# A change to a kernel

A Trainium2 kernel in Tile. Each change is traced through the code before it is run; then its result is given, and at the end why.

## The inputs

From the reference program:

~~~python
D_MODEL = 1024
BATCH = 1
SEQ = 1024
DEPTH = 2
DEC_BATCH = 1
DEC_SEQ = 32
PAST_LEN = 256
CHUNK = 64
N_MIXERS = 2
N_RET_LAYERS = (DEPTH + 1) // 2
N_GLA_LAYERS = DEPTH // 2
RET_HEADS = 4
RET_DK = D_MODEL // RET_HEADS
RET_DV = 2 * D_MODEL // RET_HEADS
RET_QK = RET_HEADS * RET_DK
RET_V = RET_HEADS * RET_DV
ROPE_BASE = 10000.0
GLA_HEADS = 4
GLA_DK = D_MODEL // 2 // GLA_HEADS
GLA_DV = D_MODEL // GLA_HEADS
GLA_QK = GLA_HEADS * GLA_DK
GLA_V = GLA_HEADS * GLA_DV
GLA_GATE_RANK = 16
GLA_TAU = 16.0
D_FF = 2816
CONV_W = 3
EPS = 1e-6
kernel_name = "hybrid_retention_gla_convffn_step"
_drawn_inputs = setup_inputs
def setup_inputs(seed: int = 0) -> dict:
    key = jax.random.key(seed)
    ks = jax.random.split(key, 24)
    nrm = lambda k, shape, s: jax.random.normal(k, shape, dtype=jnp.float32) * s
    D = D_MODEL
    return {
        "x_prompt": nrm(ks[0], (BATCH, SEQ, D), 1.0),
        "x_sample": nrm(ks[1], (DEC_BATCH, DEC_SEQ, D), 1.0),
        "state_ret": nrm(ks[2], (N_RET_LAYERS, DEC_BATCH, RET_HEADS, RET_DK, RET_DV), 0.5),
        "state_gla": nrm(ks[3], (N_GLA_LAYERS, DEC_BATCH, GLA_HEADS, GLA_DK, GLA_DV), 0.5),
        "cache_conv": nrm(ks[4], (DEPTH, DEC_BATCH, CONV_W - 1, 2 * D_FF), 1.0),
        "norm_mix": 1.0 + nrm(ks[5], (DEPTH, D), 0.02),
        "norm_ffn": 1.0 + nrm(ks[6], (DEPTH, D), 0.02),
        "norm_final": 1.0 + nrm(ks[7], (D,), 0.02),
        "ret_w_in": nrm(ks[8], (N_RET_LAYERS, D, 2 * RET_QK + 2 * RET_V), D ** -0.5),
        "ret_gn_g": 1.0 + nrm(ks[9], (N_RET_LAYERS, RET_HEADS, RET_DV), 0.02),
        "ret_w_out": nrm(ks[10], (N_RET_LAYERS, RET_V, D), RET_V ** -0.5),
        "gla_w_in": nrm(ks[11], (N_GLA_LAYERS, D, 2 * GLA_QK + 2 * GLA_V + GLA_GATE_RANK), D ** -0.5),
        "gla_w_a2": nrm(ks[12], (N_GLA_LAYERS, GLA_GATE_RANK, GLA_QK), GLA_GATE_RANK ** -0.5),
        "gla_b_a": nrm(ks[13], (N_GLA_LAYERS, GLA_QK), 0.01),
        "gla_norm_g": 1.0 + nrm(ks[14], (N_GLA_LAYERS, GLA_HEADS, GLA_DV), 0.02),
        "gla_w_out": nrm(ks[15], (N_GLA_LAYERS, GLA_V, D), GLA_V ** -0.5),
        "ffn_w_up": nrm(ks[16], (DEPTH, D, 2 * D_FF), D ** -0.5),
        "ffn_conv_w": nrm(ks[17], (DEPTH, CONV_W, 2 * D_FF), CONV_W ** -0.5),
        "ffn_conv_b": nrm(ks[18], (DEPTH, 2 * D_FF), 0.01),
        "ffn_w_down": nrm(ks[19], (DEPTH, D_FF, D), D_FF ** -0.5),
    }
def setup_inputs(seed=0):
    import zlib
    import numpy as np
    out = dict(_drawn_inputs(seed))
    spreads = {}
    factors = {'norm_final': 2.859,
     'ret_gn_g': 3.52,
     'gla_b_a': 8.0,
     'gla_norm_g': 6.459,
     'ffn_conv_b': 5.482}
    for name, (base, spread) in spreads.items():
        noise = np.random.default_rng([zlib.crc32(name.encode()), seed]).standard_normal(out[name].shape)
        drawn = base * np.exp(spread * noise) if base else spread * noise
        out[name] = __import__('jax').numpy.asarray(drawn.astype(out[name].dtype))
    for name, factor in factors.items():
        out[name] = (out[name] * factor).astype(out[name].dtype)
    return out
~~~

## The kernel

This version passes the check below. Parts that the changes do not touch are left out, as marked.

~~~python
from contextlib import ExitStack
import numpy as np
import concourse.bass as bass
import concourse.tile as tile
from concourse import mybir
from concourse._compat import with_exitstack
F32 = mybir.dt.float32
F32R = mybir.dt.float32r
U32 = mybir.dt.uint32
AF = mybir.ActivationFunctionType
ALU = mybir.AluOpType
PSUM = bass.MemoryType.PSUM
P = 128
# ... lines 14 to 16 left out
TS = 32
# ... lines 18 to 23 left out
RH, RDK, RDV = 4, 256, 512
GH, GDK, GDV = 4, 128, 256
# ... lines 26 to 42 left out
def trunk_kernel(ctx: ExitStack, tc: tile.TileContext, io):
    nc = tc.nc
    V, S, G, PE = nc.vector, nc.scalar, nc.gpsimd, nc.tensor
    def pool(name, bufs=1, **kw):
# ... lines 47 to 70 left out
    def uid():
        cnt[0] += 1
        return cnt[0]
# ... lines 74 to 128 left out
    def split_x(idx, src, kt, c0, n, after=None):
# ... lines 130 to 145 left out
        V.tensor_tensor(t_, r_, r_, op=ALU.mult)
        V.scalar_tensor_tensor(t_, t_, -0.5, m_, op0=ALU.mult, op1=ALU.mult)
        return V.scalar_tensor_tensor(r_, t_, 1.5, r_, op0=ALU.add, op1=ALU.mult)
    def rms_a(c, ps):
        i = uid()
        ss = [R[:, t0:t0 + L] for _, t0, L in minors(c)]
        if c == 2:
            ss[2] = nps[0].tile([P, 384], F32, tag="sq", name=f"sr{i}", bufs=sqb[0])[:, :P]
            G.tensor_copy(ss[2].rearrange("p (j t) -> p j t", j=4),
                          R[:, TP:T].unsqueeze(1).to_broadcast([P, 4, TS]))
        for m in range(3):
            PE.matmul(ps[:, m:m + 1], ss[m], ones[:, 0:1], start=True, stop=True)
        tm = nps[0].tile([P, 2, 3], F32, tag="tm", name=f"tm{i}", bufs=2)
        m_, t_ = tm[:, 0], tm[:, 1]
        r_ = rc[:, 3 * c:3 * c + 3]
        V.tensor_scalar(m_, ps[:, 0:3], 1.0 / D, EPS, op0=ALU.mult, op1=ALU.add)
        for ins in (S.activation(t_, m_, AF.Ln), S.activation(r_, t_, AF.Exp, scale=-0.5)):
            order(ins, table[0])
        return r_, t_, m_
    def newton(r_, t_, m_):
        V.tensor_tensor(t_, r_, r_, op=ALU.mult)
        V.scalar_tensor_tensor(t_, t_, -0.5, m_, op0=ALU.mult, op1=ALU.mult)
        return V.scalar_tensor_tensor(r_, t_, 1.5, r_, op0=ALU.add, op1=ALU.mult)
    def rms_b(c, ps):
        c0, n = CM[c]
        for m, (o, _, L) in enumerate(minors(c)):
# ... lines 172 to 183 left out
    def rms_row(ss, c0, n, ps, after=None, join=False):
# ... lines 185 to 213 left out
    def sample_x(pl):
        xs = pl.tile([P, KT, P], F32R, tag="xs", name=f"xs{uid()}")
        for j in range(4):
            S.copy(xs[:, :, j * TS:j * TS + TS], (xh if j < 3 else xl)[:, :, TP:T].bitcast(F32))
        return xs
    def value_rows(ps, w, t0, xs, x):
        for kt in range(KT):
# ... lines 221 to 227 left out
            if kt:
                PE.matmul(ps[:3 * TS], xs[:, kt, 0:3 * TS], lo, start=False, stop=False)
            PE.matmul(ps, xs[:, kt], hi, start=kt == 0, stop=kt == KT - 1)
            if kt == 0:
                PE.matmul(ps[:3 * TS], xs[:, kt, 0:3 * TS], lo, start=False, stop=False)
    def stack_left(dst, src, scale):
        a, b, c, d = [dst[j:j + TS] for j in range(0, P, TS)]
        S.activation(a, src, AF.Copy, scale=scale)
        V.scalar_tensor_tensor(b, src, scale, a.bitcast(F32), op0=ALU.mult, op1=ALU.subtract)
        S.activation(c, src, AF.Copy, scale=scale)
        S.activation(d, src, AF.Copy, scale=scale)
    def stack_v(dst, ps, r_):
        l = slice(2 * TS, 3 * TS)
# ... lines 241 to 243 left out
        V.scalar_tensor_tensor(dst[l], ps[l], r_[l], dst[l].bitcast(F32), op0=ALU.mult, op1=ALU.subtract)
# ... lines 245 to 251 left out
    def x_sums(X, x1, x2, plain=True, spare=None):
        lo, hi = slice(0, 4), slice(4, 8)
        b11, b21, b12, b22 = x1[:, lo], x1[:, hi], x2 and x2[:, lo], x2 and x2[:, hi]
        def split(o, v):
            def run():
                x_cast[0] = S.copy(X[o][:, 0], v)
                return V.tensor_tensor(X[o][:, 1], v, X[o][:, 0].bitcast(F32), op=ALU.subtract)
# ... lines 259 to 270 left out
    def seven(X, wsrc, sm, snap_room, begin, put, first):
# ... lines 272 to 275 left out
        def weight_steps(f, behind, mixed, late):
# ... lines 277 to 293 left out
            def tile(name):
                for n in names[len(tiles):names.index(name) + 1]:
                    tiles[n] = w_tile(f"{n}{uid()}")
                return tiles[name]
# ... lines 298 to 305 left out
            if late is True:
# ... lines 307 to 316 left out
            if late is True:
# ... lines 318 to 320 left out
            if mixed is not None or late is True:
                s2 = split(rg, "ws")
                last_r[0], wsl_last[0] = cast[0], split_last[0]
                if late is True:
# ... lines 325 to 329 left out
            if mixed is None and late is not True:
                s2 = split(rg, "ws")
            W[f].update({6: (s2[0][:, a], s2[1][:, a]), 3: (s2[0][:, b], s2[1][:, b]), 4: (v[:, a], v[:, b])})
            if late == "wt":
# ... lines 334 to 344 left out
        def product(f, s, i, after):
# ... lines 346 to 353 left out
            if bank not in d:
                d[bank] = sm("pu")
            ps = d[bank][:, :TH]
            wh, wl = W[f][m]
            x = X[s][m]
# ... lines 359 to 400 left out
        w2r = raw_tile("w2r")[:32, :GH * GDK]
        nc.sync.dma_start(w2r, io["w2s"])
        S.copy(wa[:, :, 0:16], war)
        V.tensor_tensor(wa[:, :, 16:32], war, wa[:, :, 0:16].bitcast(F32), op=ALU.subtract)
        S.copy(w2s[0:32], w2r)
        S.copy(w2s[32:64], w2r)
        V.tensor_tensor(w2s[64:96], w2r, w2s[0:32].bitcast(F32), op=ALU.subtract)
    def gla_masks(gp):
        ba = gp.tile([P, GH], F32, tag="ba", name="ba")
        smask = gp.tile([P, 384], F32, tag="smask", name="smask")
        dmask = gp.tile([P, P], F32, tag="dmask", name="dmask")
        lmask = gp.tile([P, 4, P // 2], U32, tag="lmask", name="lmask")
        gk.extend([ba, smask, dmask, lmask])
        for c_, name in ((ba, "ba"), (smask, "smask"), (dmask, "dmask"), (lmask, "lmask")):
            nc.sync.dma_start(c_, io[name])
    def retention():
        es = ExitStack()
        qkp = es.enter_context(pool("qkp"))
        XP = XA.rearrange("p (c f j k t) -> p c f j k t", c=4, f=2, j=2, k=4)
        def x_at(j, kt, t0):
# ... lines 421 to 424 left out
        cs = es.enter_context(pool("cs", side="right")).tile([P, 2 * T], F32, tag="cs", name="cs")
# ... lines 426 to 433 left out
        pp = es.enter_context(pool("rps", space=PSUM))
        rb = es.enter_context(pool("rb", side="right"))
        ra = es.enter_context(pool("ra", side="right"))
        rg = es.enter_context(pool("rg", side="right"))
        rp = es.enter_context(pool("rp", side="right"))
        turn = dict.fromkeys("svo", 0)
        def bank(kind, name):
            turn[kind] ^= 1
            return pp.tile([P, 512], F32, tag=kind + str(turn[kind]), name=name)
        for kind in ("s1", "pj", "v1", "o0", "o1", "v0", "s0"):
            pp.tile([P, 1 + (kind == "pj"), 512], F32, tag=kind, name=f"first_{kind}")
# ... lines 445 to 454 left out
        def value_weights(h, after=(None, None)):
# ... lines 456 to 460 left out
        for h in range(RH):
# ... lines 462 to 464 left out
            qs = rp.tile([P, 2, 2, TS], F32, tag="qs", name=f"qs{uid()}", bufs=2)
            def before(m):
                i = uid()
                t0 = m * P
                L = P if m < 8 else TS
# ... lines 470 to 496 left out
                else:
                    pl = ra.tile([P, P], F32R, tag="pl", name=f"pl{i}", bufs=2)
                    S.copy(ph, pm)
                    V.tensor_tensor(pl, pm, ph.bitcast(F32), op=ALU.subtract)
# ... lines 501 to 511 left out
                if not samp and m % 2:
                    G.tensor_copy(qs[:, :, :, 8 * c:8 * c + 8], qk[c][:, :, :, TH - 8:TH])
# ... lines 514 to 535 left out
                if m == 2 and h == 0:
                    for j in range(4):
                        for f in range(2):
                            S.copy(xs[:, 4 * f:4 * f + 4, j * TS:j * TS + TS].rearrange("p k (c t) -> p k c t", c=4),
                                   XP[:, :, f, j // 3, :, TH - 8:TH].rearrange("p c k t -> p k c t").bitcast(F32))
                return (m, i, t0, L, samp, li, s_in, sg, kept, qv, off, ph, None if samp else pl, kh,
                        None if samp else kl, vh, None if samp else vl)
            def output(ctx):
                nonlocal last_root, last_on
                m, i, t0, L, samp, li, s_in, sg, kept, qv, off, ph, pl, kh, kl, vh, vl = ctx
# ... lines 546 to 554 left out
                po = bank("o", f"po{i}")
                if cross:
                    for d in range(2):
                        PE.matmul(po[:L], qh[:, d, :L], sh[:, d], start=d == 0, stop=False)
                        PE.matmul(po[:L], ql[:, d, :L], sh[:, d], start=False, stop=False)
                        PE.matmul(po[:L], qh[:, d, :L], sl[:, d], start=False, stop=False)
                if samp:
                    PE.matmul(po[:L], ph[:, :L], vh, start=False, stop=True)
                else:
                    PE.matmul(po, ph, vh, start=not cross, stop=False)
                    PE.matmul(po, pl, vh, start=False, stop=False)
                    PE.matmul(po, ph, vl, start=False, stop=True)
# ... lines 567 to 569 left out
                st6 = V.bn_stats(bs[:L], po[:L])
# ... lines 571 to 583 left out
                last_on = S.activation(on[:L], po[:L], AF.Identity, scale=ab[:L, 2:3], bias=ab[:L, 3:4])
                def norm(sm, after=None, i=i, on=on, L=L, t0=t0, h=h, sg=sg, kept=kept):
# ... lines 586 to 592 left out
                    ot = on.rearrange("p (e t) -> p e t", e=4)
                    gated = V.tensor_tensor(ot[:, :, :L], pt[:, :, :L], sg, op=ALU.mult)
                    if after is not None:
                        order(gated, after)
                    cast = S.copy(hl[:, :, 0, :L], ot[:, :, :L])
                    V.tensor_tensor(hl[:, :, 1, :L], ot[:, :, :L], hl[:, :, 0, :L].bitcast(F32), op=ALU.subtract)
# ... lines 599 to 607 left out
            def update(ctx, after=None):
                nonlocal st
                m, i, t0, L, samp, li, s_in, sg, kept, qv, off, ph, pl, kh, kl, vh, vl = ctx
                old = s_in if samp else st
                pu = pp.tile([P, 2, RDV], F32, tag="pj", name=f"pu{i}")
                if samp:
                    for d in range(2):
                        PE.matmul(pu[:, d], kh[:, d], vh, start=True, stop=True)
                else:
                    for d in range(2):
                        PE.matmul(pu[:, d], kh[:, d], vh, start=True, stop=False)
                        PE.matmul(pu[:, d], kl[:, d], vh, start=False, stop=False)
                        PE.matmul(pu[:, d], kh[:, d], vl, start=False, stop=True)
# ... lines 621 to 649 left out
    def ret_in(XP, qk_tile, cs, decays):
        es = ExitStack()
        cos, sin = cs[:, :T], cs[:, T:]
        pp = es.enter_context(pool("rin", space=PSUM))
        gp = es.enter_context(pool("rgp", side="right"))
        XC = es.enter_context(pool("xc", side="right")).tile([P, 24 * TH], F32R, tag="XC", name="XC")
        AR = es.enter_context(pool("ari", side="right")).tile([P, 24 * TH], F32, tag="ARi", name="ARi")
        ln_exp_table(None)
        def sm(name):
            return pp.tile([P, 512], F32, tag="ps", name=f"{name}{uid()}", bufs=8)
# ... lines 660 to 663 left out
        X = [{1: XP[:, 2 * s, 0], 2: XP[:, 2 * s, 1], 5: XP[:, 2 * s + 1, 0], 3: XP[:, 2 * s + 1, 1]}
# ... lines 665 to 669 left out
        room = rooms(u=(AR, [0, 8 * TH, 12 * TH], 4 * TH), sn=(AR, [o * TH for o in (4, 5, 6, 7, 16, 17)], TH),
# ... lines 671 to 707 left out
        def row(c, xms, after, behind=None):
# ... lines 709 to 728 left out
        def parts(c, after=None):
# ... lines 730 to 780 left out
        def store(f, s):
            u = U.pop((f, s))
            j, h = units[f]
            if j != "g":
                rotate(u.rearrange("p j c t -> p j (c t)"), room("ts").rearrange("p (j t) -> p j t", j=2),
                       2 * s, 2 * TH)
                for c in range(2):
                    nc.sync.dma_start(io["scr_q"][h - 1, 2 * s + c, :, j], u[:, :, c])
                return
            order(silu(u), last_r[0])
            for d in range(2):
                S.activation(u[:, d], u[:, d], AF.Copy, scale=gn[:, 2 * h + d:2 * h + d + 1])
                dst = io["scr_sg"][2 * h + d]
                for t0, o, n in ((2 * s * 256, 0, 256), (TP + 2 * s * 8, 256, 8)):
                    nc.sync.dma_start(dst[:, t0:t0 + 2 * n].rearrange("p (c t) -> p c t", c=2),
                                      u[:, d, :, o:o + n])
        def refill(s):
            nc.gpsimd.dma_start(XP[:, 2 * s + 1, 0], io["scr_x5"][s])
        weight_sums, product, weight_steps = seven(X, wsrc, sm, lambda: room("sn"), begin, put, {})
# ... lines 800 to 810 left out
        nc.sync.dma_start(xms[:TS], io["xM_s"])
# ... lines 812 to 820 left out
        plain(1, 0, after=mm)
# ... lines 822 to 827 left out
        before = end[0]
# ... lines 829 to 833 left out
        gn = const("rgn", [P, 16], pl=gp)
# ... lines 835 to 838 left out
        plain(1, 2, after=mm)
# ... lines 840 to 844 left out
        more(1, es.enter_context(pool("xd", side="right")).tile([P, 24 * TH], F32R, tag="XD", name="XD"))
# ... lines 846 to 854 left out
        for _, s, k in sorted(seq):
# ... lines 856 to 867 left out
            if (f, s, i) == (0, 1, 4):
                next(second, None)
                last_r[0] = snap_after[0] = split_cast[0]
                store(0, 0)
# ... lines 872 to 875 left out
            if i == 6 and (f or s):
                store(f, s)
            if s == 1 and i in (2, 5) and f and turns:
                c, j = turns.pop(0)
                ts = room("ts")[:, :2 * TH].rearrange("p (j t) -> p j t", j=2)
# ... lines 881 to 886 left out
        es.close()
        return qk0
    def gla(closers):
        wa, w2s, asb, ba, smask, dmask, lmask = gk
        es = ExitStack()
        g1 = es.enter_context(pool("g1"))
        pp = es.enter_context(pool("gps", space=PSUM))
        def t384(pl, tag, dt=F32, bufs=2, w=384):
            return pl.tile([P, w], dt, tag=tag, name=f"{tag}_{uid()}", bufs=bufs)
        wq, wk, features, masked, first_mask, second_mask, last_k = {}, {}, [], [None], [None], [None], [None]
        def groups_of(c):
            return [(0, 3, P)] if c < 2 else [(0, 2, P), (2, 3, TS)]
        def qk_products(h, c, between=None):
            c0, n = CM[c]
            if c == 0:
                wq[h] = weights("w_gqk", h, 0, after=(None, masked[0]))
                wk[h] = weights("w_gqk", h, 1, after=(None, masked[0]))
            pq = t384(pp, "pj", w=512)
# ... lines 905 to 907 left out
            pk = t384(pp, "pj", w=512)
            last_k[0] = proj(pk[:, :n], wk[h], c0, n)
            return pq, pk
        def qk_out(c, ps):
            c0, n = CM[c]
            q = t384(g1, "q")
            V.tensor_tensor(q[:, :n], ps[0][:, :n], R[:, c0:c0 + n], op=ALU.mult)
            k = t384(g1, "k")
# ... lines 916 to 918 left out
        def gate(h, c):
            c0, n = CM[c]
            pz = t384(pp, "pj", w=512)
# ... lines 922 to 924 left out
            t1 = t384(g1, "t1", bufs=1)
            S.activation(t1[:, :n], pz[:, :n], AF.Abs, bias=ba[:, h:h + 1])
            t2 = t384(g1, "t2", bufs=1)
# ... lines 928 to 931 left out
            b = t384(g1, "b")
# ... lines 933 to 940 left out
        def weigh(h, c, bqk):
            b, q, k = bqk
            c0, n = CM[c]
            X = {}
            for s in LEVELS:
# ... lines 946 to 948 left out
                x = t384(g1, f"x{s}")
                dv = xv = x[:, :ncol].rearrange("p (m s) -> p m s", s=2 * s)
                G.tensor_tensor(dv, bv, bv[:, :, s - 1:s].to_broadcast([P, nblk, 2 * s]), op=ALU.subtract)
# ... lines 952 to 955 left out
                for ins in (V.tensor_tensor(xv[:, :, :s], dv[:, :, :s], kq[:, :, :s], op=ALU.mult),
                            V.tensor_tensor(xv[:, :, s:], dv[:, :, s:], qq[:, :, s:], op=ALU.mult)):
                    if masked[0] is not None:
                        order(ins, masked[0])
                    elif s <= 16:
                        order(ins, features[2])
                X[s] = x
            e = t384(g1, "e", bufs=1)
            expln(e[:, :n], b[:, :n], AF.Exp, scale=1.0 / TAU)
            ins = V.tensor_tensor(e[:, :n], e[:, :n], q[:, :n], op=ALU.mult)
            order(ins, features[2] if masked[0] is None else masked[0])
            qh = t384(g2, "qh", F32R, 2)
            ql = t384(g2, "ql", F32R, 2)
            S.copy(qh[:, :n], e[:, :n])
            ins = V.tensor_tensor(ql[:, :n], e[:, :n], qh[:, :n].bitcast(F32), op=ALU.subtract)
            if masked[0] is not None:
                order(ins, masked[0])
            eL = g2.tile([P, 3], F32, tag="eL", name=f"eL{uid()}", bufs=2)
            kd = t384(g1, "kd", bufs=1)
            for mi, (o, t0, L) in enumerate(minors(c)):
                G.tensor_tensor(kd[:, o:o + L], b[:, o:o + L],
                                b[:, o + L - 1:o + L].to_broadcast([P, L]), op=ALU.subtract)
                expln(eL[:, mi:mi + 1], b[:, o + L - 1:o + L], AF.Exp, scale=1.0 / TAU)
            expln(kd[:, :n], kd[:, :n], AF.Exp, scale=-1.0 / TAU)
            V.tensor_tensor(kd[:, :n], kd[:, :n], k[:, :n], op=ALU.mult)
            return q, k, X, qh, ql, kd, eL
        def scores(h, c, w):
# ... lines 983 to 992 stand in the diff
                            continue
                        for b in range(a, a + s, TS):
                            e = min(b + TS, a + s)
                            PE.matmul(pa[b:e, mi, a + s:a + 2 * s], X[s][:, o + b:o + e],
                                      X[s][:, o + a + s:o + a + 2 * s], start=True, stop=True)
            A = t384(g1, "A", bufs=1)
            Av = A.rearrange("p (m i) -> p m i", i=P)
            for m0, m1, L in groups:
# ... lines 1001 to 1014 stand in the diff
                        masked[0] = V.copy_predicated(
                            Av[:L, m0:m1, :L].rearrange("p m (b t) -> p m b t", t=2 * s)[:, :, :, s:],
                            lmask[:L, li, :L // 2].rearrange("p (b t) -> p b t", t=s).unsqueeze(1).to_broadcast(
                                [L, M, B, s]),
# ... lines 1019 to 1025 stand in the diff
                                  for t in ("Ah", "Al", "kh", "kl")]
            for m0, m1, L in groups:
                if L == TS:
                    stack_left(Ahv[:, m0, :L], Av[:L, m0, :L], 1.0)
                    stack_left(khv[:, m0], pkt[:L, m0], 1.0)
                    continue
                S.copy(Ahv[:L, m0:m1, :L], Av[:L, m0:m1, :L])
                V.tensor_tensor(Alv[:L, m0:m1, :L], Av[:L, m0:m1, :L], Ahv[:L, m0:m1, :L].bitcast(F32),
                                op=ALU.subtract)
                S.copy(khv[:L, m0:m1], pkt[:L, m0:m1])
                V.tensor_tensor(klv[:L, m0:m1], pkt[:L, m0:m1], khv[:L, m0:m1].bitcast(F32),
# ... lines 1037 to 1040 left out
        def mix(h, c, u, late):
# ... lines 1042 to 1050 left out
            if (h, c) == units[-1]:
                oraw = w_tile(f"oraw{uid()}").bitcast(F32)[:, :3 * GDV].rearrange(
                    "p (m e) -> p m e", m=3)
            else:
                oraw = g2.tile([P, 3, GDV], F32, tag="oraw", name=f"oraw{uid()}", bufs=2)
            ss = g2.tile([P, 3, 4], F32, tag="gss", name=f"gss{uid()}", bufs=2)
            vs = {}
            def split_state(st, tag):
                sh = g2.tile([P, GDV], F32R, tag=f"gSh{tag}", name=f"gSh{uid()}", bufs=1 if tag else 2)
                sl = g2.tile([P, GDV], F32R, tag=f"gSl{tag}", name=f"gSl{uid()}", bufs=1)
                S.copy(sh, st)
                V.tensor_tensor(sl, st, sh.bitcast(F32), op=ALU.subtract)
                return sh, sl
            if c == 2:
                st = g2.tile([P, GDV], F32, tag="gSi", name=f"gS{uid()}")
                nc.sync.dma_start(st, io["state_gla"][h])
                s_in = st, *split_state(st, "i")
# ... lines 1068 to 1074 stand in the diff
                value_rows(pv, wpart, t0, xs, lambda j, kt, t: (xl if j else xh)[:, kt, t:t + P])
                vh = g2.tile([P, GDV], F32R, tag="vh", name=f"vh{uid()}", bufs=3)
                if t0 >= TP:
                    stack_v(vh, pv, rc[:, 8:9])
                    vs[mi] = vh, None
                    return
                vl = g2.tile([P, GDV], F32R, tag="vl", name=f"vl{uid()}", bufs=3)
                S.activation(vh, pv, AF.Copy, scale=rc[:, m:m + 1])
                V.scalar_tensor_tensor(vl, pv, rc[:, m:m + 1], vh.bitcast(F32),
                                       op0=ALU.mult, op1=ALU.subtract)
                vs[mi] = vh, vl
            def attend(mi):
                o, t0, L = mins[mi]
                vh, vl = vs[mi]
                samp = t0 >= TP
                st = s_in[0] if samp else state[h]
# ... lines 1091 to 1097 stand in the diff
                    PE.matmul(pu, kh[:, mi], vh, start=True, stop=False)
                    PE.matmul(pu, kl[:, mi], vh, start=False, stop=False)
                    PE.matmul(pu, kh[:, mi], vl, start=False, stop=True)
                sn = g2.tile([P, GDV], F32, tag="gS", name=f"gS{uid()}", bufs=2)
                if cross:
                    V.scalar_tensor_tensor(sn, st, eL[:, mi:mi + 1], pu, op0=ALU.mult, op1=ALU.add)
                else:
                    S.copy(sn, pu)
                state[h] = sn
# ... lines 1107 to 1113 stand in the diff
                    PE.matmul(po, Ah[:, mi], vh, start=True, stop=False)
                    PE.matmul(po, Al[:, mi], vh, start=False, stop=False)
                    PE.matmul(po, Ah[:, mi], vl, start=False, stop=not cross)
                if cross:
                    PE.matmul(po[:L], qh[:, o:o + L], sh, start=False, stop=False)
                    PE.matmul(po[:L], ql[:, o:o + L], sh, start=False, stop=False)
                    PE.matmul(po[:L], qh[:, o:o + L], sl, start=False, stop=True)
# ... lines 1121 to 1128 stand in the diff
            def finish():
                attend(2)
            def scaled():
                for m0, m1, L in groups:
                    m_ = ss[:L, m0:m1, 1]
                    r_ = ss[:L, m0:m1, 2]
                    t_ = ss[:L, m0:m1, 3]
                    ins = V.tensor_scalar(m_, ss[:L, m0:m1, 0], 1.0 / GDV, EPS, op0=ALU.mult, op1=ALU.add)
                    if (h, c) != units[-1]:
                        order(ins, first_mask[0])
                    expln(t_, m_, AF.Ln)
                    expln(r_, t_, AF.Exp, scale=-0.5)
                    V.tensor_tensor(t_, r_, r_, op=ALU.mult)
                    V.scalar_tensor_tensor(t_, t_, -0.5, m_, op0=ALU.mult, op1=ALU.mult)
# ... lines 1143 to 1150 stand in the diff
                    ot = room()
# ... lines 1152 to 1159 stand in the diff
            c0, n = CM[c]
            ps = lv("pa")
            for kt in range(KT):
                PE.matmul(ps[:32, :n], wa[:, kt], xh[:, kt, c0:c0 + n], start=kt == 0, stop=False)
                PE.matmul(ps[:32, :n], wa[:, kt], xl[:, kt, c0:c0 + n], start=False, stop=kt == KT - 1)
            return ps
        def gates_out(c, ps):
            c0, n = CM[c]
            ar = g1.tile([32, GH * GDK], F32, tag="asr", name=f"asr{c0}")
            features.append(V.tensor_tensor(ar[:, :n], ps[:32, :n], R[:32, c0:c0 + n], op=ALU.mult))
            S.copy(asb[0:32, c0:c0 + n], ar[:, :n])
            S.copy(asb[64:96, c0:c0 + n], ar[:, :n])
# ... lines 1172 to 1178 stand in the diff
        newton(*mid[0])
        q00 = qk_out(0, p00)
        rms_b(1, lv("pr"))
        mid = mean(2)
        b00 = gate(0, 0)
        g01 = gates_in(1)
        newton(*mid)
        rms_b(2, lv("pr"))
        gates_out(1, g01)
        gates_out(2, gates_in(2))
        for f in closers:
            f()
        g2 = es.enter_context(pool("g2", side="right"))
        units = [(h, c) for h in range(GH) for c in range(3)]
        w = weigh(*units[0], (b00, *q00))
# ... lines 1194 to 1200 stand in the diff
                p = project(*nxt)
            if store:
                store[0]()
            sc = scores(*u, w)
            if store:
                store[2]()
            store = mix(*u, sc, late(store))
            if nxt:
                w = weigh(*nxt, p)
        store[0]()
        store[2]()
        tails.append(lambda sm: store[1](sm, lambda: w_tile(f"ot{uid()}").bitcast(F32)))
        es.close()
# ... lines 1214 to 1220 left out
    class Down:
# ... lines 1222 to 1229 left out
        def early(self, kt, after=None):
            c0, n = self.chunks[0]
            h = w_tile(f"hs{uid()}")
            if self.gsrc:
                h = h[:, :2 * n].rearrange("p (j t) -> p j t", j=2)
                q, k = divmod(kt, 4)
                G.dma_start(h, self.gsrc(0, q)[:, k])
# ... lines 1237 to 1243 left out
        def group(self, c, q):
            if (c, q) not in self.groups:
                h = self.room("hq").rearrange("p (k j t) -> p k j t", k=4, j=2)
                self.asked = G.dma_start(h, self.gsrc(c, q))
                self.groups[c, q] = h
            return self.groups[c, q]
        def load(self, c, kt):
# ... lines 1251 to 1254 left out
            if w is None:
                dst = self.room("kw") if kt in self.keep else None
# ... lines 1257 to 1276 left out
            hr = self.room("hr")[:, :n]
            nc.sync.dma_start(hr, self.hsrc(kt)[:, c0:c0 + n])
            hh, hl = self.room("hh"), self.room("hl")
# ... lines 1280 to 1282 left out
        def run(self, room, evict, norm_a, norm_b, done, nxt=(), nxt_sums=lambda: None, pre=None):
            self.room = room
            nk, sm, keep = self.nk, self.sm, self.keep
            todo, ss, last = [], None, None
            rows = [room("xr")[:, :KT * n].rearrange("p (k t) -> p k t", k=KT) for _, n in self.chunks]
# ... lines 1288 to 1290 left out
            for c, (c0, n) in enumerate(self.chunks):
                xr = self.xr = rows[c]
                late = nk == 16
                if c and not late:
# ... lines 1295 to 1314 left out
                for i, kt in enumerate(kts):
# ... lines 1316 to 1322 left out
                    if c == 0 and i == 3:
                        run_tails(sm)
                        if not late:
                            residual(c)
                    if late and i == 8 and c < 3:
                        order(residual(c), self.steps[-1])
                    if late and i == 1 and c == 2:
# ... lines 1330 to 1386 left out
    class Down7:
        def __init__(self, l, sm, regions, AR, HR, nxt):
            self.l, self.sm, self.AR, self.HR, self.nxt = l, sm, AR, HR, nxt
            self.at = [(reg, i) for reg, count in regions for i in range(count)]
            self.X, self.W, self.unit, self.turn = {}, {}, {}, [0, 0]
# ... lines 1392 to 1486 left out
        def plain_product(self, n, s, i):
            win = self.win[n]
            half, tile = divmod(i, 2)
# ... lines 1490 to 1533 left out
                V.tensor_tensor(d["A"][:, 0], d["A"][:, 0], ps, op=ALU.add)
# ... lines 1535 to 1544 left out
                V.tensor_tensor(d["A"][:, 1], d["A"][:, 1], ps, op=ALU.add)
# ... lines 1546 to 1628 left out
        def out(self, s, half, q, eng=V):
# ... lines 1630 to 1645 left out
        def run(self, last_conv):
# ... lines 1647 to 1653 left out
            late, todo, raws, prep = [], [], {2: self.raw_weights(2)}, None
# ... lines 1655 to 1719 left out
    def ffn_up(l, X, fc, sm, he, ready):
        cw, cc, cst, room = fc
# ... lines 1722 to 1839 left out
    def rooms(**rings):
        at = dict.fromkeys(rings, 0)
        def room(name):
# ... lines 1843 to 1846 left out
        return room
    def ring(o, size, bufs, home):
        return home, [o + i * size for i in range(bufs)], size
    def second(l, scr, wg, wo, gncol, ntile, nxt):
        last = l == 1
        idx = 2 * l + 1
        es, en = ExitStack(), ExitStack()
        nps[0] = en.enter_context(pool(f"n{l}", side="right"))
        fp = es.enter_context(pool(f"f{l}", side="right"))
        pp = es.enter_context(pool(f"pps{l}", space=PSUM))
        def sm(name):
            return pp.tile([P, 512], F32, tag="ps", name=f"{name}{uid()}", bufs=8)
# ... lines 1859 to 1865 left out
        AR = ear.enter_context(pool(f"ar{l}", side="right")).tile([P, 16 * TH + 4 * (T + 4) + 8], F32, tag="AR", name=f"AR{l}")
        ex = ExitStack()
        eg = ExitStack()
        XG = eg.enter_context(pool(f"xg{l}")).tile([P, 8 * TH], F32R, tag="XG", name=f"XG{l}")
        XH = ex.enter_context(pool(f"xh{l}")).tile([P, 8 * TH], F32R, tag="XH", name=f"XH{l}")
        XB = ex.enter_context(pool(f"xb{l}")).tile([P, 32 * TH], F32R, tag="XB", name=f"XB{l}")
# ... lines 1872 to 1897 left out
        with ExitStack():
            X = x_room([(XB, 0), (XB, 1), (XB, 2), (XB, 3), (XH, 0), (XG, 0)])
# ... lines 1900 to 1904 left out
            def evict(c, nt, a, ps, ss):
# ... lines 1906 to 1908 left out
                if nt % 2:
                    def store(x=d1.xr, behind=d1.asked):
                        order(G.dma_start(scr_x[:, nt - 1:nt + 1, c0:c0 + n], x[:, nt - 1:nt + 1]), behind)
                    if nt < KT - 1:
                        store()
                    else:
                        stores.append(store)
                return ins
            def norm(c, ss, after=None):
                ins = rms_row(ss, *CQ[c], sm("pn"), after, c < 3)
# ... lines 1919 to 1927 left out
            def done(c, xr, spare=None):
                c0, n = CQ[c]
                def scale(k):
                    def run(behind=None):
                        a = xr[:, k:k + 4]
                        ins = V.tensor_tensor(a, a, R[:, c0:c0 + n].unsqueeze(1).to_broadcast([P, 4, n]), op=ALU.mult)
# ... lines 1934 to 1936 left out
                if c % 2 == 0:
                    first.append(xr)
                    a, b = x_sums(X[c // 2], xr, None)
                    return [scale(0), a, scale(4), b]
                a, b = x_sums(X[c // 2], first[-1], xr, True, spare)
# ... lines 1942 to 1950 left out
            sums, go = ffn_up(l, X, (cw, cc, cst, uroom), sm, *[AR[:, o:o + T] for o in (2 * (T + 2), 3 * T + 4)])
# ... lines 1952 to 1962 left out
        es.close()
# ... lines 1964 to 1979 left out
def _quarters(a):
    n, m = TP // 4, TS // 4
    return np.concatenate([a[..., s] for c in range(4)
                           for s in (slice(c * n, c * n + n), slice(TP + c * m, TP + c * m + m))], -1)
def _constants():
    f = np.float32
    e = (-np.arange(128, dtype=f) / f(128.0)).astype(np.float64)
    inv = np.power(10000.0, e).astype(f)
    pos = np.concatenate([np.arange(TP), PAST + np.arange(TS)]).astype(f)
    ang = (inv[:, None] * pos[None, :]).astype(f).astype(np.float64)
    c = {"cos": _quarters(np.cos(ang).astype(f)), "sin": _quarters(np.sin(ang).astype(f))}
    i = np.arange(P)
    rmask = np.zeros((P, RH, P), np.float64)
    rcol = np.zeros((P, RH, 4), np.float64)
    for h in range(RH):
        g = GAMMA[h]
        rmask[:, h, :] = np.where(i[:, None] <= i[None, :], RDK ** -0.5 * g ** (-(i[:, None] + 1.0)), 0.0)
        rcol[:, h, 0] = g ** (127.0 - i) * RDK ** -0.5
        rcol[:, h, 1] = np.where(i < TS, g ** np.maximum(31.0 - i, 0.0), 0.0) * RDK ** -0.5
        rcol[:, h, 2] = g ** (i + 1.0)
        rcol[:, h, 3] = g ** (2.0 * (i + 1.0))
    c["rmask"] = rmask.astype(f)
    c["rcol"] = rcol.astype(f)
    c["ident"] = np.eye(P, dtype=f)
    j, q = i[:, None], i[None, :]
    def level(s):
        return (j // (2 * s) == q // (2 * s)) & (j % (2 * s) < s) & (q % (2 * s) >= s)
    c["dmask"] = ((j == q) | level(64) | level(32) | level(16)).astype(f)
    c["lmask"] = np.stack([level(s)[:, i % (2 * s) >= s] for s in LOW], 1).astype(np.uint32)
    sm = np.ones((P, 384), f)
    sm[:, ::P] = 0.0
    c["smask"] = sm
    return c
def _seven_down(w):
    n_k = NF // 2
    w = w.reshape(n_k, 2, P, 4, 2, P)
    out = []
# ... lines 2017 to 2022 left out
    return np.concatenate(out)
def _layout(inp):
    a = {k: np.asarray(v) for k, v in inp.items()}
    asc = np.ascontiguousarray
# ... lines 2027 to 2033 left out
    x = np.concatenate([a["x_prompt"][0], a["x_sample"][0]], 0)
# ... lines 2035 to 2038 left out
    g = np.stack([a["norm_mix"][0], a["norm_ffn"][0], a["norm_mix"][1], a["norm_ffn"][1], a["norm_final"]])
# ... lines 2040 to 2042 left out
    d["w_rqk"] = asc(np.stack([np.stack([qk[2 * h], qk[2 * h + 1], qk[8 + 2 * h], qk[9 + 2 * h]])
                               for h in range(RH)]))
    d["w_rv"] = np.stack([vtiles(w[:, 2048 + RDV * h:2048 + RDV * (h + 1)], 2) for h in range(RH)])
# ... lines 2046 to 2052 left out
    d["w_gqk"] = asc(np.stack([np.stack([qk[h], qk[4 + h]]) for h in range(GH)]))
    d["w_gv"] = np.stack([vtiles(w[:, 1024 + GDV * h:1024 + GDV * (h + 1)], 4) for h in range(GH)])
    d["w_gg"] = ktiles(w[:, 2048:3072])
    d["w_ga"] = asc(w[:, 3072:].reshape(KT, P, 16).transpose(1, 0, 2))
    d["w2s"] = asc(np.concatenate([a["gla_w_a2"][0]] * 2, 0))
# ... lines 2058 to 2060 left out
    d["w_up"] = np.stack([ktiles(a["ffn_w_up"][l]) for l in range(2)])
    d["w_down7"] = np.stack([_seven_down(a["ffn_w_down"][l]) for l in range(2)])
    cw = np.concatenate([a["ffn_conv_w"], a["ffn_conv_b"][:, None]], 1)
# ... lines 2064 to 2067 left out
_OUTS = {
# ... lines 2069 to 2071 left out
    "o_gla_p": (GH, GDK, GDV),
    "o_gla_s": (GH, GDK, GDV),
# ... lines 2074 to 2077 left out
def kernel(**inputs):
# ... lines 2079 to 2094 left out
    return (
        np.ascontiguousarray(y[:TP])[None],
        np.ascontiguousarray(y[TP:])[None],
# ... lines 2098 to 2101 left out
        np.ascontiguousarray(cv[:, :2])[:, None],
        np.ascontiguousarray(cv[:, 2:])[:, None],
    )
~~~

## The check

Each version is built for the chip and then run in the instruction-level simulator with its race detector on. The run must end, and the outputs must be finite and agree with the reference within bounds. A version can fail by a data race, a semaphore race, a deadlock, NaN or inf, wrong values, a read of memory that it has not written, or a refusal by the build. The simulator fills memory that was never written with NaN and refuses most reads of bytes that still belong to an earlier tile. Tile gives a tile its slot at its first write; tiles of one tag take their slots in the order in which the code first writes them, while other ready work may be reordered; a deadlock over slots is found when the kernel is built.

## Change 1, to the kernel above

~~~diff
--- before.py
+++ after.py
@@ -983,10 +983,10 @@
             q, k, X, qh, ql, kd, eL = w
             mins = minors(c)
             groups = groups_of(c)
-            pa = pp.tile([P, 3, P], F32, tag="lv", name=f"pa{uid()}", bufs=2)
             for mi, (o, t0, L) in enumerate(mins):
                 for a in range(0, L, TS):
-                    PE.matmul(pa[a:a + TS, mi, :L], k[:, o + a:o + a + TS], q[:, o:o + L], start=True, stop=True)
+                    PE.matmul(pa[a:a + TS, mi, a:a + TS], k[:, o + a:o + a + TS], q[:, o + a:o + a + TS],
+                              start=True, stop=True)
                 for s in (64, 32, 16):
                     for a in range(0, L, 2 * s):
                         if a + 2 * s > L:
@@ -1001,14 +1001,14 @@
                 first_mask[0] = masked[0] = V.tensor_tensor(Av[:L, m0:m1, :L], pa[:L, m0:m1, :L],
                                             dmask[:L, :L].unsqueeze(1).to_broadcast([L, m1 - m0, L]), op=ALU.mult)
             for l0 in range(0, len(LOW), 2):
-                pl = pp.tile([P, 2, 3, P // 2], F32, tag="lv", name=f"pl{uid()}", bufs=2)
+                pl = pls[l0 // 2]
                 two = [(li, LOW[li], pl[:, li - l0]) for li in (l0, l0 + 1)]
                 for li, s, p_ in two:
                     for mi, (o, t0, L) in enumerate(mins):
                         for a in range(0, L, TS):
-                            PE.matmul(p_[a:a + TS, mi, :L // 2], X[s][:, o + a:o + a + TS],
-                                      X[s][:, o:o + L].rearrange("p (b t) -> p b t", t=2 * s)[:, :, s:],
-                                      start=True, stop=True)
+                            x = X[s][:, o + a:o + a + TS]
+                            PE.matmul(p_[a:a + TS, mi, a // 2:a // 2 + TS // 2], x,
+                                      x.rearrange("p (b t) -> p b t", t=2 * s)[:, :, s:], start=True, stop=True)
                 for li, s, p_ in two:
                     for m0, m1, L in groups:
                         M, B = m1 - m0, L // (2 * s)
@@ -1019,7 +1019,7 @@
                             p_[:L, m0:m1, :L // 2].rearrange("p m (b t) -> p m b t", t=s))
             if c == 1:
                 second_mask[0] = masked[0]
-            pkt = pp.tile([P, 3, P], F32, tag="lv", name=f"pkt{uid()}", bufs=2)
+            pkt = pp.tile([P, 3, P], F32, tag="lv", name=f"pkt{uid()}")
             for mi, (o, t0, L) in enumerate(mins):
                 PE.transpose(pkt[:L, mi], kd[:, o:o + L], ident)
             Ahv, Alv, khv, klv = [t384(g2, t, F32R, 2).rearrange("p (m i) -> p m i", i=P)
@@ -1068,7 +1068,7 @@
             def value(mi):
                 o, t0, L = mins[mi]
                 m = t0 // P
-                pv = pp.tile([P, GDV], F32, tag="v", name=f"pv{uid()}", bufs=2)
+                pv = half(vo[0])
                 def wpart(kt):
                     ev = slice((kt % 4) * GDV, (kt % 4) * GDV + GDV)
                     return [w_[:, ev] for w_ in wv[h][kt // 4]]
@@ -1091,7 +1091,7 @@
                 cross = st is not None
                 if cross:
                     sh, sl = s_in[1:] if samp else split_state(st, "")
-                pu = pp.tile([P, GDV], F32, tag="ou", name=f"ouu{uid()}", bufs=2)
+                pu = half(vo[1])
                 if samp:
                     PE.matmul(pu, kh[:, mi], vh, start=True, stop=True)
                 else:
@@ -1107,7 +1107,7 @@
                 if t0 >= TP - P:
                     dst = io["o_gla_s"] if samp else io["o_gla_p"]
                     nc.sync.dma_start(dst[h], sn)
-                po = pp.tile([P, GDV], F32, tag="ou", name=f"ou{uid()}", bufs=2)
+                po = half(vo[1])
                 if samp:
                     PE.matmul(po[:L], Ah[:, mi, :L], vh, start=True, stop=False)
                 else:
@@ -1121,8 +1121,9 @@
                 S.activation(oraw[:L, mi], po[:L], AF.Square, accum_out=ss[:L, mi, 0:1])
                 S.copy(oraw[:L, mi], po[:L])
             value(0)
+            late(0)
             value(1)
-            late()
+            late(1)
             attend(0)
             value(2)
             attend(1)
@@ -1143,8 +1144,8 @@
                     V.scalar_tensor_tensor(r_, t_, 1.5, r_, op0=ALU.add, op1=ALU.mult)
                     for mi in range(m0, m1):
                         V.tensor_scalar(oraw[:L, mi], oraw[:L, mi], ss[:L, mi, 2:3], None, op0=ALU.mult)
-            def store(lv, room):
-                for e in range(2):
+            def store(lv, room, es=(0, 1)):
+                for e in es:
                     pt = lv("pt")[:, :3 * P].rearrange("p (m i) -> p m i", m=3)
                     for mi, (o, t0, L) in enumerate(mins):
                         PE.transpose(pt[:, mi, :L], oraw[:L, mi, e * P:e * P + P], ident[:L, :L])
@@ -1152,8 +1153,17 @@
                     S.copy(ot[:, :n], pt.rearrange("p m i -> p (m i)")[:, :n])
                     nc.sync.dma_start(scr_og[2 * h + e, :, c0:c0 + n], ot[:, :n])
             return finish, store, scaled
+        pa = pp.tile([P, 3, P], F32, tag="pa", name="pa")
+        pls = [pp.tile([P, 2, 3, P // 2], F32, tag=f"pl{i}", name=f"pl{i}") for i in range(2)]
+        vo = [pp.tile([P, 2, GDV], F32, tag=t, name=t) for t in ("v", "ou")]
+        vo = [[b[:, 0], b[:, 1]] for b in vo]
+        def half(b):
+            b.reverse()
+            return b[1]
+        for t in (pa, *pls):
+            V.memset(t, 0.0)
         def lv(name):
-            return pp.tile([P, 3, P], F32, tag="lv", name=f"{name}{uid()}", bufs=2).rearrange("p m t -> p (m t)")
+            return pp.tile([P, 3, P], F32, tag="lv", name=f"{name}{uid()}").rearrange("p m t -> p (m t)")
         def expln(*a, **kw):
             order(S.activation(*a, **kw), table[0])
         def gates_in(c):
@@ -1172,7 +1182,7 @@
             V.tensor_tensor(asb[32:64, c0:c0 + n], ar[:, :n], asb[0:32, c0:c0 + n].bitcast(F32),
                             op=ALU.subtract)
         def mean(c):
-            return rms_a(c, pp.tile([P, GDV], F32, tag="v", name=f"pn{uid()}", bufs=2))
+            return rms_a(c, half(vo[0]))
         g00 = gates_in(0)
         mid = []
         p00 = qk_products(0, 0, lambda: (gates_out(0, g00), mid.append(mean(1))))
@@ -1194,7 +1204,7 @@
         xs = sample_x(g2)
         store = None
         def late(store):
-            return lambda: store and store[1](lv, lambda: t384(g2, "ot"))
+            return lambda e: store and store[1](lv, lambda: t384(g2, "ot"), (e,))
         for i, u in enumerate(units):
             nxt = units[i + 1] if i + 1 < len(units) else None
             if nxt:
~~~

### Trace

1. Hunks in order.
- H1: the per-unit `pa` (tag "lv") goes; the `k`·`q` matmul shrinks to the diagonal block `pa[a:a + TS, mi, a:a + TS]`.
- H2: `pl = pls[l0 // 2]`; low-level matmuls shrink to `p_[a:a + TS, mi, a // 2:a // 2 + TS // 2]`.
- H3: `pkt`, tag "lv", loses `bufs=2`.
- H4: `pv = half(vo[0])`.
- H5, H6: `pu` and `po` become `half(vo[1])`.
- H7: `late()` becomes `late(0)` and `late(1)` around `value(1)`.
- H8: `store` takes `es`.
- H9: new PSUM tiles `pa`, `pl0`, `pl1`, `v`, `ou`, helper `half`, three `V.memset`, and `lv` loses `bufs=2`.
- H10: `mean` uses `half(vo[0])`.
- H11: `late` passes `(e,)`.

2. PSUM banks in pool "gps". Before: "pj" 2 slots of 512 fp32, "lv" 2, "v" 2, "ou" 2, giving 8, which matches the 8 banks. After: "pj" 2; "lv" 1; `pa` 384 fp32 = 1536 B, 1 bank; `pl0` and `pl1` 2·3·64 = 384 fp32, 1 bank each; `v` and `ou` 2·256 fp32 = 2048 B, 1 bank each. Sum 2+1+1+2+1+1 = 8 banks, 16384 B per partition, an exact fit. This takes the default from `def pool(name, bufs=1, **kw)`; the body of `pool` is left out.

3. Names. `pa`, `pls`, `vo`, `half` become locals of `gla`, bound before `g00 = gates_in(0)`. `scores`, `value`, `attend` and `mean` read them as closures afterwards. The parameter `es` of `store` shadows the ExitStack only inside `store`. The tail call `store[1](sm, lambda: ...)` passes two arguments and gets `(0, 1)`. In the first unit `store` is None, so `late(0)` returns None. All names resolve.

4. Does the `pa` mask read unwritten PSUM? The reader is `V.tensor_tensor(Av[:L, m0:m1, :L], pa[:L, m0:m1, :L], dmask...)`. For L = 128 the writes are:
- diagonal blocks at a = 0, 32, 64, 96;
- s = 64: rows 0:32 and 32:64, columns 64:128;
- s = 32: rows 0:32 columns 32:64, rows 64:96 columns 96:128;
- s = 16: rows a:a+16, columns a+16:a+32, inside the diagonal blocks.

The lower block triangle, such as rows 32:64 columns 0:32, is never written by TensorE. `V.memset(t, 0.0)` covers the whole tile first, with a 4-byte dtype, which VectorE may write to PSUM. The Trainium skill, "PSUM — Partial Sum Buffer", states that a first matmul clears the written-bits over its bank and quadrants but leaves the data. So those cells stay 0.0, and 0.0 times a mask of 0 is 0. No NaN enters `A` here.

5. Is every cell with `dmask` = 1 fresh in each unit? `dmask` is `(j == q) | level(64) | level(32) | level(16)`. The diagonal lies in the diagonal blocks; each level is rewritten by the matmuls of step 4, all `start=True, stop=True`, so they overwrite. For c = 2, mi = 2, L = 32: a = 0 writes rows 0:32, columns 0:32; s = 64 and 32 hit `a + 2 * s > L` and skip; the group `(2, 3, TS)` reads `pa[:32, 2:3, :32]`. Stale values from c = 1 outside that block are not read, and the next c = 0 rewrites them. Values agree with the old form.

6. The `pls` indices. `lmask` has 4 levels, so `len(LOW)` is 4 and l0 = 0, 2 select `pls[0]`, `pls[1]`; the values of `LOW` are left out, and the printed levels 64, 32, 16 leave those below 16. Packed column of query q is (q // 2s)·s + (q % 2s − s). For q in a:a+32 with 2s dividing 32 this runs a/2 to a/2+16: a = 0 gives 0:16, a = 32 gives 16:32, a = 96 gives 48:64. The moving operand `x.rearrange(...)[:, :, s:]` has (32/2s)·s = 16 columns, matching `TS // 2`. `level(s)` needs `j // (2 * s) == q // (2 * s)`, so row j and query q share a 32-block, and every selected cell is fresh. `copy_predicated` reads the whole `p_[:L, m0:m1, :L // 2]`, which the memset has initialised.

7. Reuse of `pa` and `pls` across units. The next unit's matmuls overwrite bytes that VectorE read in this unit. These are accesses to one tile, and Tile tracks write-after-read on a tile, so the matmul waits on the reader. No slot is requested again, so no slot cycle arises from them.

8. The halves. `half` reverses and returns `b[1]`: calls give half 0, 1, 0, ... For `v`: `mean(1)` half 0, `mean(2)` half 1, then `value(0)` 0, `value(1)` 1, `value(2)` 0, next unit 1, 0, 1. In `rms_a` the write `ps[:, m:m + 1]` is read by `V.tensor_scalar(m_, ps[:, 0:3], ...)` in the same call. In `value`, `pv` is read by `S.activation(vh, pv, ...)` and the VectorE op before the function returns. For `ou`, each `attend` calls twice, so `pu` is always half 0 and `po` half 1, each read inside `attend`. No half is overwritten before its readers in program order.

9. Can one group's `start=True` clear the bits of an open group in the shared bank? In `attend` the `pu` group ends (`stop=True`) before `PE.matmul(po, Ah[:, mi], vh, start=True, ...)`. In `value_rows`, `start=kt == 0` covers all 128 partitions first and the group closes at `kt == KT - 1`; lines 221 to 227 are left out. The Trainium skill, "TensorE: Matmul & The Clock Gate", states that matmuls start and end in program order. The remaining question is the scheduler interleaving two groups on TensorE. A new group in the same bank follows the VectorE and ScalarE reads of the other half under step 10, and those reads follow the close of the earlier group, so the groups are separated.

10. Bank conflict: TensorE writes `po` (half 1) while VectorE reads `pu` (half 0) in `V.scalar_tensor_tensor(sn, st, eL..., pu, ...)`; likewise `value(1)` against the readers of `value(0)`. The PSUM page warns that two engines on one bank and quadrant collide even at different addresses. Both halves are slices of one tile, `pp.tile([P, 2, GDV], ...)`, and Tile serialises any same-bank pair of two engines within one tensor. All these matmuls read operands starting at partition 0, so no two row tiles share the bank.

11. One slot for "lv". Order: `g00` is written in `gates_in(0)` and read in `gates_out(0, g00)` inside `qk_products`, before `lv("pr")`. Then `gate(0, 0)`, `g01 = gates_in(1)`, `rms_b(2, lv("pr"))`, and only afterwards `gates_out(1, g01)`. So `pr` needs the single slot while the reader of `g01` comes later in the code. Is that a cycle? `gates_out(1, g01)` reads `ps[:32, :n]` and `R[:32, c0:c0 + n]` for chunk 1, which `rms_b(1, ...)` served earlier; the tokens of `minors(2)` belong to chunk 2. It writes `ar` (tag "asr", last used by `gates_out(0)`) and `asb` columns of chunk 1. Nothing printed makes it depend on `rms_b(2)`, and ready work may be reordered, so it runs, frees `g01`, and `pr` gets the slot. The `R` writes of `rms_b`, lines 172 to 183, are left out.

12. "lv" in the unit loop: `pkt` is read by `S.copy(khv...)`, `V.tensor_tensor(klv...)` and `stack_left` inside `scores`; `pt` for e = 0 and 1 is read by `S.copy(ot[:, :n], ...)` at once. Each is released before the next is written. `store[2]()` (`scaled`) still precedes both `late` calls, and `oraw` keeps `bufs=2`.

13. Weighing. Space fits at 8 banks, memset covers the unwritten cells, and the values match. The riskiest points are the single "lv" slot between `g01` and `pr`, closed by `gates_out(1, g01)` depending only on chunk 1 of `R`, and the shared banks of `v` and `ou`, closed by `pp.tile([P, 2, GDV], ...)` being one tile. A slot deadlock at build is the likeliest residual fault; the forecast is a pass.

Verdict before the run: it passes the check (chance of passing: 66 in 100).

### Result

The version passed the check.

## Why change 1 passed

A near version read memory that it had not written, or went out of bounds:

~~~text
RuntimeError: Attempt to read data for psum tensor pa1036_17893 (id: 598) accessed memory that's potentially conflicting with
  - pr1005_17682 (line 1158, id: 589)
  - pr1013_17728 (line 1158, id: 593)
~~~

From that version to this one (the hunks that bear on the fault; 10 others are left out):

~~~diff
--- before.py
+++ after.py
@@ -984,5 +984,4 @@
             mins = minors(c)
             groups = groups_of(c)
-            pa = pp.tile([P, 3, P], F32, tag="lv", name=f"pa{uid()}", bufs=2)
             for mi, (o, t0, L) in enumerate(mins):
                 for a in range(0, L, TS):
@@ -997,10 +996,11 @@
                             PE.matmul(pa[b:e, mi, a + s:a + 2 * s], X[s][:, o + b:o + e],
                                       X[s][:, o + a + s:o + a + 2 * s], start=True, stop=True)
+            A = t384(g1, "A", bufs=1)
             Av = A.rearrange("p (m i) -> p m i", i=P)
             for m0, m1, L in groups:
-                first_mask[0] = masked[0] = V.copy_predicated(
-                    Av[:L, m0:m1, :L], dmask[:L, :L].unsqueeze(1).to_broadcast([L, m1 - m0, L]), pa[:L, m0:m1, :L])
+                first_mask[0] = masked[0] = V.tensor_tensor(Av[:L, m0:m1, :L], pa[:L, m0:m1, :L],
+                                            dmask[:L, :L].unsqueeze(1).to_broadcast([L, m1 - m0, L]), op=ALU.mult)
             for l0 in range(0, len(LOW), 2):
-                pl = pp.tile([P, 2, 3, P // 2], F32, tag="lv", name=f"pl{uid()}", bufs=2)
+                pl = pls[l0 // 2]
                 two = [(li, LOW[li], pl[:, li - l0]) for li in (l0, l0 + 1)]
                 for li, s, p_ in two:
@@ -1153,8 +1154,15 @@
                     nc.sync.dma_start(scr_og[2 * h + e, :, c0:c0 + n], ot[:, :n])
             return finish, store, scaled
-        A = t384(g1, "A", bufs=1)
-        G.memset(A, 0.0)
+        pa = pp.tile([P, 3, P], F32, tag="pa", name="pa")
+        pls = [pp.tile([P, 2, 3, P // 2], F32, tag=f"pl{i}", name=f"pl{i}") for i in range(2)]
+        vo = [pp.tile([P, 2, GDV], F32, tag=t, name=t) for t in ("v", "ou")]
+        vo = [[b[:, 0], b[:, 1]] for b in vo]
+        def half(b):
+            b.reverse()
+            return b[1]
+        for t in (pa, *pls):
+            V.memset(t, 0.0)
         def lv(name):
-            return pp.tile([P, 3, P], F32, tag="lv", name=f"{name}{uid()}", bufs=2).rearrange("p m t -> p (m t)")
+            return pp.tile([P, 3, P], F32, tag="lv", name=f"{name}{uid()}").rearrange("p m t -> p (m t)")
         def expln(*a, **kw):
             order(S.activation(*a, **kw), table[0])
~~~

The narrowed matmuls no longer fill `pa`. Diagonal blocks and levels 64, 32 and 16 cover 10 of the 16 blocks of 32×32, yet the `dmask` product reads all of `pa[:L, m0:m1, :L]`. In the original kernel the matmul into `pa[a:a + TS, mi, :L]` wrote every column, which protected this read.

Now `pa` and `pls` are allocated once, and `for t in (pa, *pls): V.memset(t, 0.0)` writes every byte under their names. The Trainium skill, "PSUM — Partial Sum Buffer", states that a first matmul clears status bits, not data, so the 6 lower blocks stay 0.0.

The deciding rule comes from the message: in the simulator, most reads may not cover bytes still held by an earlier tile. The near version took a fresh "lv" tile per unit and zeroed only the SBUF tile, `G.memset(A, 0.0)`. The message names `pa1036_17893` against `pr1005_17682` and `pr1013_17728`, tiles of `lv("pr")` in the same tag. It names no instruction; the reader is likely `V.copy_predicated(..., pa[:L, m0:m1, :L])`, whose access spans the unwritten blocks whatever the mask holds. Its per-unit `pl` has the same gap (not run that far); here the memset covers it. On a chip the predicate would likely discard those bytes; neither version was run on one.

The trace in hindsight. Step 4 decided it, with step 6 doing the same for `pls`: the memset covers the cells that the narrowed matmuls skip. Step 13 ranked the "lv" slot and the shared banks above this place, where the near version broke. Step 2 rested on the left-out body of `pool`, step 6 on the unprinted `LOW`, and step 11 on the left-out `R` writes of `rms_b`. Step 9 rested on left-out lines of `value_rows` and assumed that same-bank serialisation keeps groups apart. The pass settles, for build and simulator only, that 8 banks fit, one "lv" slot gives no deadlock, and the halves of `v` and `ou` raise no race.

To carry over. When a matmul is narrowed to part of a PSUM tile, list the cells that the later read spans, masked ones included, and check that each was written under that tile's own name. Zeroing the destination does not cover the source; a long-lived tile zeroed once does.
